# A change to a kernel

A Trainium2 kernel in raw Bass for eight cores. Each change is traced through the code before it is run; then its result is given, and at the end why.

## The inputs

From the reference program:

~~~python
D_MODEL = 1024
BATCH = 8
SEQ = 8192
DEPTH = 2
ATTN_WIDTH = D_MODEL // 2
HGRN_WIDTH = D_MODEL - ATTN_WIDTH
HEAD_DIM = 64
N_ATTN_HEADS = ATTN_WIDTH // HEAD_DIM
HGRN_EXPAND = 128
N_HGRN_HEADS = HGRN_WIDTH // HGRN_EXPAND
HGRN_HEAD_DIM = HGRN_WIDTH // N_HGRN_HEADS
DILATED_CONFIGS = ((128, 1), (512, 4), (2048, 16))
ATTN_BLOCK = 128
ROPE_THETA = 500000.0
ROPE_DIM = HEAD_DIM // 4
HGRN_CHUNK = 64
D_FF = 2816
FFN_RES_WEIGHT = 0.5
DEEPNORM_ALPHA = (2 * DEPTH) ** 0.25
DEEPNORM_BETA = (8 * DEPTH) ** -0.25
LN_EPS = 1e-5
RMS_EPS = 1e-6
N_SUBLAYERS = 3
IN_SPLITS = [int(s) for s in np.cumsum([ATTN_WIDTH] * 3 + [HGRN_WIDTH] * 3)]
IN_COLS = 3 * ATTN_WIDTH + 4 * HGRN_WIDTH
kernel_name = 'hybrid_dilated_attn_hgrn2_macaron'
def setup_inputs(seed: int = 0) -> dict:
    key = jax.random.key(seed)
    ks = jax.random.split(key, 16)
    nrm = jax.random.normal
    x = nrm(ks[0], (BATCH, SEQ, D_MODEL), jnp.float32)
    c = nrm(ks[1], (BATCH, D_MODEL), jnp.float32)
    positions = jnp.broadcast_to(jnp.arange(SEQ, dtype=jnp.int32)[None, :], (BATCH, SEQ))
    ln_g = 1.0 + 0.02 * nrm(ks[2], (DEPTH, N_SUBLAYERS, D_MODEL), jnp.float32)
    ln_b = 0.02 * nrm(ks[3], (DEPTH, N_SUBLAYERS, D_MODEL), jnp.float32)
    ada_w = nrm(ks[4], (DEPTH, D_MODEL, N_SUBLAYERS * 3 * D_MODEL), jnp.float32) * (0.1 * D_MODEL ** -0.5)
    ada_b = 0.02 * nrm(ks[5], (DEPTH, N_SUBLAYERS * 3 * D_MODEL), jnp.float32)
    ffn1_w_in = nrm(ks[6], (DEPTH, D_MODEL, 2 * D_FF), jnp.float32) * D_MODEL ** -0.5
    ffn1_w_out = nrm(ks[7], (DEPTH, D_FF, D_MODEL), jnp.float32) * (D_FF ** -0.5 * DEEPNORM_BETA)
    ffn2_w_in = nrm(ks[8], (DEPTH, D_MODEL, 2 * D_FF), jnp.float32) * D_MODEL ** -0.5
    ffn2_w_out = nrm(ks[9], (DEPTH, D_FF, D_MODEL), jnp.float32) * (D_FF ** -0.5 * DEEPNORM_BETA)
    mix_w_in = nrm(ks[10], (DEPTH, D_MODEL, IN_COLS), jnp.float32) * D_MODEL ** -0.5
    mix_w_out = nrm(ks[11], (DEPTH, D_MODEL, D_MODEL), jnp.float32) * (D_MODEL ** -0.5 * DEEPNORM_BETA)
    hgrn_norm_w = 1.0 + 0.02 * nrm(ks[12], (DEPTH, HGRN_WIDTH), jnp.float32)
    hgrn_lb_logits = 0.5 * nrm(ks[13], (DEPTH, HGRN_WIDTH), jnp.float32)
    return {'x': x, 'c': c, 'positions': positions, 'ln_g': ln_g, 'ln_b': ln_b,
            'ada_w': ada_w, 'ada_b': ada_b,
            'ffn1_w_in': ffn1_w_in, 'ffn1_w_out': ffn1_w_out,
            'ffn2_w_in': ffn2_w_in, 'ffn2_w_out': ffn2_w_out,
            'mix_w_in': mix_w_in, 'mix_w_out': mix_w_out,
            'hgrn_norm_w': hgrn_norm_w, 'hgrn_lb_logits': hgrn_lb_logits}
~~~

## The kernel

This version passes the check below. Parts that the changes do not touch are left out, as marked.

~~~python
import math
from contextlib import ExitStack
import numpy as np
import concourse.bass as bass
import concourse.mybir as mybir
from concourse.bass_utils import run_bass_kernel_spmd
F32 = mybir.dt.float32
BF16 = mybir.dt.bfloat16
I32 = mybir.dt.int32
AF = mybir.ActivationFunctionType
ALU = mybir.AluOpType
D = 1024
NCH = 8
DEPTH = 2
DFF = 2816
# ... lines 16 to 22 left out
V_LNG = 144
V_LNB = 192
V_C = 240
# ... lines 26 to 31 stand in the diff
        self.es = es
        self.sems = {}
        self.cnt = {}
        self.seen = {}
        self.engs = {"pe": nc.tensor, "act": nc.scalar, "dve": nc.vector, "pool": nc.gpsimd, "sp": nc.sync}
        for n in self.engs:
            self.sems[n] = es.enter_context(nc.semaphore("s_" + n))
# ... lines 39 to 44 stand in the diff
            self.dsems[name] = [s, 0]
        return self.dsems[name]
    def wait(self, en, tok):
        if tok is None:
            return
        if isinstance(tok, list):
            for t in tok:
                self.wait(en, t)
            return
        key, sem, val = tok
        if self.seen[en].get(key, 0) >= val:
            return
# ... lines 57 to 62 stand in the diff
        inst.then_inc(self.sems[en], 1)
        return ("e_" + en, self.sems[en], self.cnt[en])
    def last(self, en):
        if self.cnt[en] == 0:
            return None
        return ("e_" + en, self.sems[en], self.cnt[en])
    def dma(self, en, deps, dname, out, in_):
        self.wait(en, deps)
        d = self.dsem(dname)
        self.engs[en].dma_start(out=out, in_=in_).then_inc(d[0], 16)
        d[1] += 16
        return ("d_" + dname, d[0], d[1])
    def all_tokens(self):
        toks = [self.last(n) for n in self.engs if self.cnt[n]]
        toks += [("d_" + k, v[0], v[1]) for k, v in self.dsems.items() if v[1]]
        return toks
    def barrier(self):
        toks = self.all_tokens()
        for en in self.engs:
            self.wait(en, toks)
class Buf:
    def __init__(self, t):
        self.t = t
        self.w = {}
        self.r = {}
def _deps(reads, writes, deps, en=None):
# ... lines 89 to 105 left out
def opb(tr, en, reads, writes, fn, deps=None):
    tok = tr.op(en, _deps(reads, writes, deps, en), fn)
    _mark(tok, reads, writes)
    return tok
def dmab(tr, en, dname, reads, writes, out, in_, deps=None):
    tok = tr.dma(en, _deps(reads, writes, deps), dname, out, in_)
    _mark(tok, reads, writes)
    return tok
def interleave(gens):
    gens = list(gens)
    while gens:
        for g in list(gens):
            try:
                next(g)
            except StopIteration:
                gens.remove(g)
class Builder:
    def __init__(self, S, layers=DEPTH, debug_outs=(), stop_after=None):
        self.S = S
# ... lines 125 to 127 left out
    def sb(self, es, name, shape, dt):
        self.uid = getattr(self, "uid", 0) + 1
        return es.enter_context(self.nc.sbuf_tensor("sb%d_%s" % (self.uid, name), shape, dt))
    def ps(self, es, name, shape, dt=F32):
        self.uid = getattr(self, "uid", 0) + 1
        return es.enter_context(self.nc.psum_tensor("ps%d_%s" % (self.uid, name), shape, dt))
    def build(self):
        S = self.S
        nc = bass.Bass("TRN2", target_bir_lowering=False)
        self.nc = nc
        dt_ = nc.dram_tensor
# ... lines 139 to 145 stand in the diff
        self.w_ffn_out = [dt_("ffn1_w_out", [DEPTH, DFF, D], F32, kind="ExternalInput").ap(),
                          dt_("ffn2_w_out", [DEPTH, DFF, D], F32, kind="ExternalInput").ap()]
        self.w_mix_in = dt_("mix_w_in", [DEPTH, D, IN_COLS], F32, kind="ExternalInput").ap()
        self.w_mix_out = dt_("mix_w_out", [DEPTH, D, D], F32, kind="ExternalInput").ap()
        self.out = dt_("out", [S, D], F32, kind="ExternalOutput").ap()
        def scratch(name, shape, dt):
            kind = "ExternalOutput" if name in self.debug_outs else "Internal"
            return dt_(name, shape, dt, kind=kind).ap()
# ... lines 154 to 159 stand in the diff
            self.tr = Tracker(nc, es)
            self.setup(es)
# ... lines 162 to 164 left out
    def setup(self, es):
        nc, tr = self.nc, self.tr
# ... lines 167 to 186 stand in the diff
            psa = self.ps(es2, "psa", [128, 512], F32)
            cond = self.sb(es2, "cond", [128, 8], F32)
            wbuf = [self.sb(es2, "adaw%d" % i, [128, 8, 1152], F32) for i in range(2)]
# ... lines 190 to 201 left out
            blk = 0
            for l in range(self.layers):
                for cb in range(8):
# ... lines 205 to 208 left out
                    for j in range(9):
                        col = l * 72 + cb * 9 + j
# ... lines 211 to 217 left out
            ta = tr.op("dve", [tm, tv], lambda e: e.tensor_tensor(
                out=self.ada[:, 0:n], in0=psa[:, 0:n], in1=self.vecs[:, V_ADAB:V_ADAB + n], op=ALU.add))
            tlast = ta
            for l in range(self.layers):
                for sub in range(3):
                    base = l * 72 + sub * 24
                    rw = 1.0 if sub == 1 else 0.5
                    t1 = tr.op("dve", ta, lambda e: e.tensor_copy(out=self.msc[:, base:base + 8], in_=self.ada[:, base:base + 8]))
                    t2 = tr.op("dve", ta, lambda e: e.tensor_scalar(
                        out=self.msc[:, base + 8:base + 16], in0=self.ada[:, base + 8:base + 16],
                        scalar1=1.0, scalar2=None, op0=ALU.add))
                    tlast = tr.op("dve", ta, lambda e: e.tensor_scalar(
                        out=self.msc[:, base + 16:base + 24], in0=self.ada[:, base + 16:base + 24],
                        scalar1=1.0, scalar2=rw / ALPHA, op0=ALU.add, op1=ALU.mult))
            self.setup_tok = [tlast, t1, t2, tv]
            self.dump("ada", self.ada[:], [128, DEPTH * 72])
# ... lines 234 to 239 stand in the diff
        d = self.nc.dram_tensor("dbg_" + name, list(shape), dt, kind="ExternalOutput").ap()
        self.tr.dma("sp", self.tr.all_tokens(), "dbg", d, ap)
# ... lines 242 to 265 left out
    def transpose_in(self):
        nc, tr, S = self.nc, self.tr, self.S
# ... lines 268 to 300 left out
        nc, tr, S = self.nc, self.tr, self.S
# ... lines 302 to 336 left out
    def rope_setup(self):
        nc, tr, S = self.nc, self.tr, self.S
        CW = min(2048, S)
        PI = math.pi
        with ExitStack() as es:
            posi = Buf(self.sb(es, "r_pi", [128, CW], I32))
            ang = Buf(self.sb(es, "r_ang", [128, CW], F32))
            m1 = Buf(self.sb(es, "r_m1", [128, CW], F32))
# ... lines 345 to 352 stand in the diff
                opb(tr, "dve", [posi], [ang], lambda e: e.tensor_copy(out=ang.t[:], in_=posi.t[:]))
                opb(tr, "dve", [cK], [ang], lambda e: e.tensor_scalar(
                    out=ang.t[:], in0=ang.t[:], scalar1=invf, scalar2=None, op0=ALU.mult))
# ... lines 356 to 373 left out
            t1 = tr.op("pool", self.setup_tok, lambda e: e.memset(self.lbv[:], 0.0))
# ... lines 375 to 377 left out
            t4 = tr.op("dve", t3, lambda e: e.tensor_scalar(
                out=self.oml[:], in0=self.lbv[:], scalar1=-1.0, scalar2=1.0, op0=ALU.mult, op1=ALU.add))
            self.lb_tok = [t3, t4]
            tr.barrier()
# ... lines 382 to 596 stand in the diff
        with ExitStack() as es:
            B = lambda name, shape, dt: Buf(self.sb(es, name, shape, dt))
            P = lambda name, shape, dt=F32: Buf(self.ps(es, name, shape, dt))
            cK = Buf(None)
            cK.w = {t[0]: t for t in self.const_tok + self.lb_tok + self.setup_tok}
            wh = B("h_w", [128, NCH, 2048], BF16)
            ht = [B("h_ht%d" % i, [128, NCH, 512], BF16) for i in range(2)]
# ... lines 604 to 623 left out
            tri4 = B("h_tri", [64, 256], BF16)
            rmask = B("h_rm", [128, 512], F32)
            psp = [P("h_pp%d" % i, [128, 512]) for i in range(4)]
# ... lines 627 to 629 left out
            pst = psp[0]
            pstT = psp[0].t.bitcast(BF16)
            psm = psA
            cnt = {"pp": 0, "po": 0, "am": 0, "t": 0, "go": 0}
            def nxt(k, n):
                v = cnt[k] % n
                cnt[k] += 1
# ... lines 637 to 643 stand in the diff
            for h in range(4):
                opb(tr, "pool", [], [ST[h]], lambda e: e.memset(ST[h].t[:], 0.0))
                opb(tr, "pool", [], [STb[h]], lambda e: e.memset(STb[h].t[:], 0.0))
            for kc in range(NCH):
                dmab(tr, "pool", "h_w%d" % kc, [], [wh], wh.t[:, kc, :],
# ... lines 649 to 657 left out
            def hA(j):
                t0 = j * 512
                tb = j % 2
# ... lines 661 to 798 left out
    def ffn(self, l, sub, src, dst, hdst=None):
        nc, tr, S = self.nc, self.tr, self.S
        is_ffn = sub != 1
        T = 256 if is_ffn else 512
        which = 0 if sub == 0 else 1
        base = l * 72 + sub * 24
        sh = lambda c: self.msc[:, base + c:base + c + 1]
# ... lines 806 to 814 left out
        with ExitStack() as es:
# ... lines 816 to 863 left out
            def load_h(it):
                b = it % nxb
                t0 = it * T
                tl = tr.dma("sp", x_free[b], "f_l%d" % b, xt[b][:],
                            src[:, t0:t0 + T].rearrange("(c p) t -> p c t", p=128))
                th = []
                if is_ffn:
                    for c in range(NCH):
                        th.append(tr.op("act", [tl, h_free[0], self.setup_tok], lambda e: e.activation(
                            out=ht[0][:, c, :], in_=xt[b][:, c, :], func=AF.Identity, bias=sh(c), scale=sc(c))))
                else:
                    hb_ = it % nhb
                    th = tr.dma("sp", hid_free[hb_], "f_lm%d" % hb_, hid[hb_][:],
                                self.mixT[:, t0:t0 + T].rearrange("(c p) t -> p c t", p=128))
                return tl, th
# ... lines 879 to 950 left out
            for it in range(NT_):
# ... lines 952 to 969 left out
                def mm2_gen(b, hbi, tl, thid, tz, tzb, it=it):
# ... lines 971 to 973 left out
                    for dc in range(NCH):
                        pb = Fv["ny"] % 3
# ... lines 976 to 980 left out
                        t1 = tr.op("dve", [tm, tl, self.setup_tok], lambda e: e.scalar_tensor_tensor(
# ... lines 982 to 988 left out
                        tzb.append([t2, t3])
                        hid_free[hbi] = tm
                        yield
                interleave([mm2_gen(b, hbi, tl, thid, tz, tzb)] + gens)
# ... lines 993 to 1015 stand in the diff
    v[V_ADAB:V_ADAB + 144] = ada_b.reshape(144, 128)
    v[V_LNG:V_LNG + 48] = ln_g.reshape(48, 128)
# ... lines 1018 to 1022 left out
def make_in_maps(inputs, ncores, S):
    g = lambda k: np.ascontiguousarray(np.asarray(inputs[k]))
    consts = host_consts()
# ... lines 1026 to 1039 left out
def kernel(**inputs):
    S = 8192
# ... lines 1042 to 1045 left out
~~~

## The check

Each version is built for the chip and then run in the instruction-level simulator with its race detector on. The run must end, and the outputs must be finite and agree with the reference within bounds. A version can fail by a data race, a semaphore race, a deadlock, NaN or inf, wrong values, a read of memory that it has not written, or a refusal by the build. The simulator fills memory that was never written with NaN and refuses most reads of bytes that still belong to an earlier tile. The race detector takes semaphore waits and drains, with what follows from them, as order. Queue order serves between TensorE's matmuls and transposes, except in the row-tile case below; on another engine it does not order a compute instruction's write after an earlier compute instruction's read, whatever the distance. It also counts as data races, when nothing orders them, two engines on one PSUM bank and 32-partition quadrant, reads included; two matmuls from different row tiles of one tiling mode into one bank and quadrant; and two Pool instructions in which different Q7 cores both read or both write the same 16 partitions, the cores being counted from each operand's start partition. A wait on an engine's compute instruction covers its earlier compute instructions. Most reads of SBUF or PSUM bytes last written under another tensor's name are refused, padding included.

## Change 1, to the kernel above

~~~diff
--- before.py
+++ after.py
@@ -26,6 +26,11 @@
 V_NW = 248
 V_LB = 256
 NVEC = 264
+C_INVF = 128
+C_MK = 256
+C_TRI = 1024
+NCST = 1152
+BIG = 3.0e38
 class Tracker:
     def __init__(self, nc, es):
         self.nc = nc
@@ -39,6 +44,7 @@
             self.cnt[n] = 0
             self.seen[n] = {}
         self.dsems = {}
+        self.pool_serial = False
     def dsem(self, name):
         if name not in self.dsems:
             s = self.es.enter_context(self.nc.semaphore("d_" + name))
@@ -57,6 +63,8 @@
         self.engs[en].wait_ge(sem, val)
         self.seen[en][key] = val
     def op(self, en, deps, inst_fn):
+        if en == "pool" and self.pool_serial:
+            self.wait(en, self.last(en))
         self.wait(en, deps)
         inst = inst_fn(self.engs[en])
         self.cnt[en] += 1
@@ -139,7 +147,7 @@
         self.x_in = dt_("x", [S, D], F32, kind="ExternalInput").ap()
         self.pos_in = dt_("pos", [1, S], I32, kind="ExternalInput").ap()
         self.vecs_in = dt_("vecs", [NVEC, 128], F32, kind="ExternalInput").ap()
-        self.consts_in = dt_("consts", [128, 1024], F32, kind="ExternalInput").ap()
+        self.consts_in = dt_("consts", [128, NCST], F32, kind="ExternalInput").ap()
         self.ada_w = dt_("ada_w", [DEPTH, D, 9 * D], F32, kind="ExternalInput").ap()
         self.w_ffn_in = [dt_("ffn1_w_in", [DEPTH, D, 2 * DFF], F32, kind="ExternalInput").ap(),
                          dt_("ffn2_w_in", [DEPTH, D, 2 * DFF], F32, kind="ExternalInput").ap()]
@@ -154,6 +162,7 @@
         self.xT = [scratch("xT0", [D, S], F32), scratch("xT1", [D, S], F32)]
         self.mixT = scratch("mixT", [D, S], BF16)
         self.hT = scratch("hT", [D, S], BF16)
+        self.vD = scratch("vD", [S, 1024], BF16)
         self.cosT = scratch("cosT", [128, S], F32)
         self.sinT = scratch("sinT", [128, S], F32)
         with ExitStack() as es:
@@ -167,20 +176,28 @@
         self.ident_f = self.sb(es, "ident_f", [128, 128], F32)
         self.ident_b = self.sb(es, "ident_b", [128, 128], BF16)
         self.ones_b = self.sb(es, "ones_b", [128, 128], BF16)
-        self.cst = self.sb(es, "cst", [128, 1024], F32)
+        self.ccol = self.sb(es, "ccol", [128, 2], F32)
+        self.mk = self.sb(es, "mk", [128, 3, 256], BF16)
+        self.tri = self.sb(es, "tri", [128, 128], BF16)
         self.vecs = self.sb(es, "vecs", [128, NVEC], F32)
         self.ada = self.sb(es, "ada", [128, DEPTH * 72], F32)
         self.msc = self.sb(es, "msc", [128, DEPTH * 72], F32)
-        t0 = tr.dma("sp", None, "setup_c", self.cst[:], self.consts_in)
-        tok = tr.op("dve", t0, lambda e: e.tensor_copy(out=self.ident_f[:], in_=self.cst[:, 0:128]))
-        tokb = tr.op("dve", tok, lambda e: e.tensor_copy(out=self.ident_b[:], in_=self.cst[:, 0:128]))
-        tok1 = tr.op("pool", None, lambda e: e.memset(self.ones_b[:], 1.0))
         self.lbv = self.sb(es, "lbv", [128, 8], F32)
         self.oml = self.sb(es, "oml", [128, 8], F32)
         self.epst = self.sb(es, "epst", [128, 4], F32)
+        es0 = ExitStack()
+        cst = self.sb(es0, "cst", [128, NCST], F32)
+        t0 = tr.dma("sp", None, "setup_c", cst[:], self.consts_in)
+        tok = tr.op("dve", t0, lambda e: e.tensor_copy(out=self.ident_f[:], in_=cst[:, 0:128]))
+        tokb = tr.op("dve", tok, lambda e: e.tensor_copy(out=self.ident_b[:], in_=cst[:, 0:128]))
+        tokm = tr.op("dve", t0, lambda e: e.tensor_copy(
+            out=self.mk[:].rearrange("p a b -> p (a b)"), in_=cst[:, C_MK:C_MK + 768]))
+        tokt = tr.op("dve", t0, lambda e: e.tensor_copy(out=self.tri[:], in_=cst[:, C_TRI:C_TRI + 128]))
+        tokc = tr.op("dve", t0, lambda e: e.tensor_copy(out=self.ccol[:], in_=cst[:, C_INVF:C_INVF + 2]))
+        tok1 = tr.op("pool", None, lambda e: e.memset(self.ones_b[:], 1.0))
         tok2 = tr.op("pool", None, lambda e: e.memset(self.epst[:, 0:1], LN_EPS / (ALPHA * ALPHA)))
         tok3 = tr.op("pool", None, lambda e: e.memset(self.epst[:, 1:2], RMS_EPS))
-        self.const_tok = [tok, tokb, tok1, tok2, tok3, t0]
+        self.const_tok = [tokc, tok1, tok3, t0]
         with ExitStack() as es2:
             vraw = self.sb(es2, "vraw", [128, 3, 128], F32)
             pst = self.ps(es2, "pst", [128, 512], F32)
@@ -234,6 +251,7 @@
             self.dump("msc", self.msc[:], [128, DEPTH * 72])
             self.dump("vecs", self.vecs[:], [128, NVEC])
             tr.barrier()
+        es0.close()
     def dump(self, name, ap, shape, dt=F32):
         if not self.debug_outs:
             return
@@ -345,8 +363,8 @@
             m2 = Buf(self.sb(es, "r_m2", [128, CW], F32))
             cK = Buf(None)
             cK.w = {t[0]: t for t in self.const_tok}
-            invf = self.cst[:, 128:129]
-            halfpi = self.cst[:, 129:130]
+            invf = self.ccol[:, 0:1]
+            halfpi = self.ccol[:, 1:2]
             for i in range(S // CW):
                 a, b = i * CW, (i + 1) * CW
                 dmab(tr, "sp", "r_l", [], [posi], posi.t[:], self.pos_in[0:1, a:b].partition_broadcast(128))
@@ -382,215 +400,303 @@
     def attn(self, l):
         nc, tr, S = self.nc, self.tr, self.S
         NSEG = S // 2048
+        NIT = NSEG * 4
+        tr.pool_serial = True
         with ExitStack() as es:
             B = lambda name, shape, dt: Buf(self.sb(es, name, shape, dt))
             P = lambda name, shape, dt=F32: Buf(self.ps(es, name, shape, dt))
             cK = Buf(None)
             cK.w = {t[0]: t for t in self.const_tok}
-            wq = B("a_wq", [128, NCH, 640], BF16)
-            ht = [B("a_ht%d" % i, [128, NCH, 512], BF16) for i in range(2)]
-            cs = [B("a_cs%d" % i, [128, 512], F32) for i in range(2)]
-            sn = [B("a_sn%d" % i, [128, 512], F32) for i in range(2)]
+            wq = [B("a_wq%d" % k, [128, 1536], BF16) for k in range(NCH)]
+            ht = [B("a_ht%d" % i, [128, NCH, 512], BF16) for i in range(5)]
+            hv = B("a_hv", [128, NCH, 512], BF16)
+            cs = [B("a_cs%d" % i, [128, 512], F32) for i in range(4)]
+            sn = [B("a_sn%d" % i, [128, 512], F32) for i in range(4)]
             t1b = [B("a_t1%d" % i, [128, 512], F32) for i in range(2)]
-            t2b = [B("a_t2%d" % i, [128, 512], F32) for i in range(2)]
-            qs = [[B("a_q%d%d" % (p, o), [128, 2048], BF16) for o in range(3)] for p in range(2)]
-            ks = [[B("a_k%d%d" % (p, o), [128, 2048], BF16) for o in range(3)] for p in range(2)]
-            vt = [B("a_vt%d" % o, [128, 2048], BF16) for o in range(3)]
-            V = [[B("a_V%d%d" % (p, o), [128, 16, 128], BF16) for o in range(3)] for p in range(2)]
-            pT = [B("a_pT%d" % i, [128, 512], BF16) for i in range(4)]
-            accN = B("a_accN", [128, 2048], F32)
-            accD = B("a_accD", [128, 2048], F32)
-            ao = [B("a_ao%d" % i, [128, 2048], BF16) for i in range(2)]
-            masks = [B("a_mk%d" % i, [128, 512], BF16) for i in range(3)]
-            psp = [P("a_pp%d" % i, [128, 512]) for i in range(2)]
-            pss = [P("a_ps%d" % i, [128, 512]) for i in range(4)]
-            psn = [P("a_pn%d" % i, [128, 512]) for i in range(2)]
-            pst = psp[0]
-            pstT = psp[0].t.bitcast(BF16)
-            mP, mC, mN = self.cst[:, 256:384], self.cst[:, 384:512], self.cst[:, 512:640]
-            for mi, pat in enumerate([(mP, mC, mP, mC), (mN, mC, mP, mC), (mN, mC, mN, mC)]):
-                for q_, src_ in enumerate(pat):
-                    opb(tr, "dve", [cK], [masks[mi]], lambda e: e.tensor_copy(
-                        out=masks[mi].t[:, q_ * 128:(q_ + 1) * 128], in_=src_))
-            cnt = {"pp": 0, "ps": 0, "pn": 0, "pT": 0, "tile": 0, "ao": 0}
+            shb = [B("a_sh%d" % i, [128, 512], F32) for i in range(2)]
+            qz = [B("a_q%d" % i, [128, 2, 2048], BF16) for i in range(2)]
+            ks = [B("a_k%d" % i, [128, 2048], BF16) for i in range(6)]
+            vst = [B("a_vs%d" % i, [128, 1024], BF16) for i in range(2)]
+            v16 = [B("a_v16%d" % i, [128, 2, 4, 256], BF16) for i in range(3)]
+            v4 = [B("a_v4%d" % i, [128, 4, 256], BF16) for i in range(4)]
+            v1 = [B("a_v1%d" % i, [128, 5, 256], BF16) for i in range(2)]
+            pT = [B("a_pT%d" % i, [128, 2, 512], BF16) for i in range(3)]
+            acc = [B("a_ac%d" % h, [128, 2048], F32) for h in range(2)]
+            rD = B("a_rD", [128, 2048], F32)
+            ao = B("a_ao", [128, 2048], BF16)
+            pp = [P("a_pp%d" % i, [128, 512]) for i in range(2)]
+            pss = [P("a_ps%d" % i, [128, 2, 512]) for i in range(2)]
+            pn = [P("a_pn%d" % i, [128, 512]) for i in range(2)]
+            vDb = [Buf(None) for _ in range(NSEG)]
+            cnt = {}
             def nxt(k, n):
-                v = cnt[k] % n
-                cnt[k] += 1
-                return v
-            prev_done = {}
-            def phaseA(c, s_, gate=None):
-                par = s_ % 2
-                if s_ == 0:
-                    for g, col0 in ((0, c * 128), (2, 512 + c * 128), (4, 1024 + c * 128)):
-                        dmab(tr, "pool", "a_w%d" % g, [], [wq], wq.t[:, :, g * 128:(g + 1) * 128],
-                             self.w_mix_in[l, :, col0:col0 + 128].rearrange("(k p) n -> p k n", p=128))
-                    for g in (0, 2):
-                        opb(tr, "pool", [], [wq], lambda e: e.memset(wq.t[:, :, (g + 1) * 128:(g + 2) * 128], 0.0))
-                        for hh in range(2):
-                            so = g * 128 + hh * 64
-                            do = (g + 1) * 128 + hh * 64
-                            opb(tr, "dve", [], [wq], lambda e: e.tensor_scalar(
-                                out=wq.t[:, :, do:do + 8], in0=wq.t[:, :, so + 8:so + 16], scalar1=-1.0, scalar2=None, op0=ALU.mult))
-                            opb(tr, "dve", [], [wq], lambda e: e.tensor_copy(
-                                out=wq.t[:, :, do + 8:do + 16], in_=wq.t[:, :, so:so + 8]))
+                v = cnt.get(k, 0)
+                cnt[k] = v + 1
+                return v % n
+            for kc in range(NCH):
+                dmab(tr, "pool", "a_w%d" % kc, [], [wq[kc]], wq[kc].t[:],
+                     self.w_mix_in[l, kc * 128:(kc + 1) * 128, 0:1536])
+            for b in vst:
+                opb(tr, "pool", [], [b], lambda e: e.memset(b.t[:], 1.0))
+            for b in qz:
+                opb(tr, "pool", [], [b], lambda e: e.memset(b.t[:], 0.0))
+            MASK = [(i // 8) * 8 + (i % 8) for i in range(32)]
+            for i in range(8):
+                MASK[i], MASK[8 + i] = 8 + i, i
+            htile = {}
+            def load_h(s_, jl):
+                b = nxt("ht", 5)
+                t0 = s_ * 2048 + jl * 512
+                dmab(tr, "sp", "a_lh%d" % b, [], [ht[b]], ht[b].t[:],
+                     self.hT[:, t0:t0 + 512].rearrange("(k p) t -> p k t", p=128))
+                htile[(s_, jl)] = ht[b]
+            def load_cs(s_, jl):
+                t0 = s_ * 2048 + jl * 512
+                dmab(tr, "sp", "a_lc%d" % jl, [], [cs[jl]], cs[jl].t[:], self.cosT[:, t0:t0 + 512])
+                dmab(tr, "sp", "a_ls%d" % jl, [], [sn[jl]], sn[jl].t[:], self.sinT[:, t0:t0 + 512])
+            def projV(s_, jl):
+                t0 = s_ * 2048 + jl * 512
+                dmab(tr, "sp", "a_lv", [], [hv], hv.t[:],
+                     self.hT[:, t0:t0 + 512].rearrange("(k p) t -> p k t", p=128))
+                yield
+                for blk in range(4):
+                    pv = pp[nxt("pp", 2)]
+                    for kc in range(NCH):
+                        opb(tr, "pe", [wq[kc], hv], [pv], lambda e: e.matmul(
+                            pv.t[:], lhsT=hv.t[:, kc, blk * 128:(blk + 1) * 128], rhs=wq[kc].t[:, 1024:1536],
+                            start=(kc == 0), stop=(kc == NCH - 1)))
+                        if kc == 3:
+                            yield
+                    vb_ = nxt("vst", 2)
+                    vb = vst[vb_]
+                    for par in range(2):
+                        opb(tr, "act", [pv], [vb], lambda e: e.copy(
+                            out=vb.t[:].rearrange("p (c z n) -> p c z n", c=4, z=4)[:, :, 3 * par, :],
+                            in_=pv.t[:].rearrange("p (c z n) -> p c z n", c=4, z=2)[:, :, par, :]))
+                    dmab(tr, "sp", "a_sv%d" % vb_, [vb], [vDb[s_]],
+                         self.vD[t0 + blk * 128:t0 + (blk + 1) * 128, :], vb.t[:])
                     yield
+            def projQK(s_, c):
+                i_ = s_ * 4 + c
                 for jl in range(4):
-                    t0 = s_ * 2048 + jl * 512
-                    hb = nxt("tile", 2)
-                    dmab(tr, "sp", "a_lh%d" % hb, [], [ht[hb]], ht[hb].t[:],
-                         self.hT[:, t0:t0 + 512].rearrange("(k p) t -> p k t", p=128))
-                    dmab(tr, "sp", "a_lc%d" % hb, [], [cs[hb]], cs[hb].t[:], self.cosT[:, t0:t0 + 512])
-                    dmab(tr, "sp", "a_ls%d" % hb, [], [sn[hb]], sn[hb].t[:], self.sinT[:, t0:t0 + 512])
-                    nat = slice(jl * 512, (jl + 1) * 512)
-                    for gi, (g, dest) in enumerate(((0, qs[par]), (2, ks[par]))):
-                        while gi == 1 and gate is not None and not prev_done.get(gate, False):
-                            yield
-                        pa = psp[nxt("pp", 2)]
+                    h_ = htile[(s_, jl)]
+                    for g, dest in ((0, qz[i_ % 2]), (1, ks[i_ % 6])):
+                        pa = pp[nxt("pp", 2)]
+                        col = g * 512 + c * 128
                         for kc in range(NCH):
-                            opb(tr, "pe", [wq, ht[hb]], [pa], lambda e: e.matmul(
-                                pa.t[:], lhsT=wq.t[:, kc, g * 128:(g + 1) * 128], rhs=ht[hb].t[:, kc, :],
+                            opb(tr, "pe", [wq[kc], h_], [pa], lambda e: e.matmul(
+                                pa.t[:], lhsT=wq[kc].t[:, col:col + 128], rhs=h_.t[:, kc, :],
                                 start=(kc == 0), stop=(kc == NCH - 1)))
-                        opb(tr, "dve", [pa, cs[hb]], [t1b[gi]], lambda e: e.tensor_tensor(
-                            out=t1b[gi].t[:], in0=pa.t[:], in1=cs[hb].t[:], op=ALU.mult))
-                        pb = psp[nxt("pp", 2)]
-                        for kc in range(NCH):
-                            opb(tr, "pe", [wq, ht[hb]], [pb], lambda e: e.matmul(
-                                pb.t[:], lhsT=wq.t[:, kc, (g + 1) * 128:(g + 2) * 128], rhs=ht[hb].t[:, kc, :],
-                                start=(kc == 0), stop=(kc == NCH - 1)))
-                        opb(tr, "dve", [pb, sn[hb]], [t2b[gi]], lambda e: e.tensor_tensor(
-                            out=t2b[gi].t[:], in0=pb.t[:], in1=sn[hb].t[:], op=ALU.mult))
-                        opb(tr, "pool", [t1b[gi], t2b[gi]], [dest[0]], lambda e: e.tensor_tensor(
-                            out=dest[0].t[:, nat], in0=t1b[gi].t[:], in1=t2b[gi].t[:], op=ALU.add))
-                        opb(tr, "pool", [dest[0]], [dest[1]], lambda e: e.tensor_copy(
-                            out=dest[1].t[:].rearrange("p (r n i) -> p r n i", r=4, n=4)[:, :, jl, :],
-                            in_=dest[0].t[:, nat].rearrange("p (i r) -> p r i", r=4)))
-                        opb(tr, "act", [dest[0]], [dest[2]], lambda e: e.copy(
-                            out=dest[2].t[:].rearrange("p (r j i) -> p r j i", r=16, j=4)[:, :, jl, :],
-                            in_=dest[0].t[:, nat].rearrange("p (i r) -> p r i", r=16)))
-                        yield
-                    pv = psp[nxt("pp", 2)]
-                    for kc in range(NCH):
-                        opb(tr, "pe", [wq, ht[hb]], [pv], lambda e: e.matmul(
-                            pv.t[:], lhsT=wq.t[:, kc, 512:640], rhs=ht[hb].t[:, kc, :],
-                            start=(kc == 0), stop=(kc == NCH - 1)))
-                    opb(tr, "act", [pv], [vt[0]], lambda e: e.copy(out=vt[0].t[:, nat], in_=pv.t[:]))
-                    opb(tr, "pool", [vt[0]], [vt[1]], lambda e: e.tensor_copy(
-                        out=vt[1].t[:].rearrange("p (r n i) -> p r n i", r=4, n=4)[:, :, jl, :],
-                        in_=vt[0].t[:, nat].rearrange("p (i r) -> p r i", r=4)))
-                    opb(tr, "dve", [vt[0]], [vt[2]], lambda e: e.tensor_copy(
-                        out=vt[2].t[:].rearrange("p (r j i) -> p r j i", r=16, j=4)[:, :, jl, :],
-                        in_=vt[0].t[:, nat].rearrange("p (i r) -> p r i", r=16)))
-                    yield
-                for o in range(3):
-                    for half in range(2):
-                        for k_ in range(8):
-                            blk = half * 8 + k_
-                            opb(tr, "pe", [vt[o], cK], [pst], lambda e: e.transpose(
-                                pstT[:, k_ * 128:(k_ + 1) * 128], vt[o].t[:, blk * 128:(blk + 1) * 128], self.ident_b[:]))
-                        opb(tr, "act" if half == 0 else "dve", [pst], [V[par][o]],
-                            (lambda e: e.copy(out=V[par][o].t[:, half * 8:(half + 1) * 8, :],
-                                              in_=pstT[:].rearrange("p (k n) -> p k n", k=8))) if half == 0 else
-                            (lambda e: e.tensor_copy(out=V[par][o].t[:, half * 8:(half + 1) * 8, :],
-                                                     in_=pstT[:].rearrange("p (k n) -> p k n", k=8))))
-                        yield
-            def phaseB(c, s_):
-                par = s_ % 2
-                order = ([(2, p_) for p_ in range(8)] + [(1, p_) for p_ in (0, 2, 4, 6)] + [(0, 0)]
-                         + [(1, p_) for p_ in (1, 3, 5, 7)] + [(0, p_) for p_ in range(1, 8)])
-                def scores(o, lbp):
-                    prevs = []
-                    for bb in range(2):
-                        lb = lbp * 2 + bb
-                        if o == 0:
-                            pv_ = (par, lb - 1) if lb > 0 else ((1 - par, 15) if s_ > 0 else None)
-                        elif o == 1:
-                            pv_ = (par, lb - 1) if lb % 4 > 0 else ((1 - par, lb + 3) if s_ > 0 else None)
+                            if kc == 3:
+                                yield
+                        tb = nxt("t1", 2)
+                        t1, sh = t1b[tb], shb[tb]
+                        opb(tr, "dve", [pa], [sh], lambda e: e.stream_shuffle(out=sh.t[:], in_=pa.t[:], mask=MASK))
+                        opb(tr, "dve", [pa, cs[jl]], [t1], lambda e: e.tensor_tensor(
+                            out=t1.t[:], in0=pa.t[:], in1=cs[jl].t[:], op=ALU.mult))
+                        opb(tr, "pool", [sn[jl]], [sh], lambda e: e.tensor_tensor(
+                            out=sh.t[:], in0=sh.t[:], in1=sn[jl].t[:], op=ALU.mult))
+                        if g == 1:
+                            opb(tr, "pool", [t1, sh], [dest], lambda e: e.tensor_tensor(
+                                out=dest.t[:, jl * 512:(jl + 1) * 512], in0=t1.t[:], in1=sh.t[:], op=ALU.add))
                         else:
-                            pv_ = (1 - par, lb) if s_ > 0 else None
-                        prevs.append(pv_)
-                    mk = masks[0] if prevs[0] is not None else (masks[1] if prevs[1] is not None else masks[2])
-                    sps = [pss[nxt("ps", 4)] for _ in range(2)]
-                    for hh in range(2):
-                        opb(tr, "pe", [mk, cK], [sps[hh]], lambda e: e.matmul(
-                            sps[hh].t[:], lhsT=self.ident_b[:], rhs=mk.t[:], start=True, stop=False))
-                    for bb in range(2):
-                        lb = lbp * 2 + bb
-                        last = (bb == 1)
-                        if prevs[bb] is not None:
-                            pp, pl = prevs[bb]
                             for hh in range(2):
                                 rows = slice(hh * 64, (hh + 1) * 64)
-                                opb(tr, "pe", [ks[pp][o], qs[par][o]], [sps[hh]], lambda e: e.matmul(
-                                    sps[hh].t[:, bb * 256:bb * 256 + 128], lhsT=ks[pp][o].t[rows, pl * 128:(pl + 1) * 128],
-                                    rhs=qs[par][o].t[rows, lb * 128:(lb + 1) * 128], start=False, stop=False))
-                        for hh in range(2):
-                            rows = slice(hh * 64, (hh + 1) * 64)
-                            opb(tr, "pe", [ks[par][o], qs[par][o]], [sps[hh]], lambda e: e.matmul(
-                                sps[hh].t[:, bb * 256 + 128:bb * 256 + 256], lhsT=ks[par][o].t[rows, lb * 128:(lb + 1) * 128],
-                                rhs=qs[par][o].t[rows, lb * 128:(lb + 1) * 128], start=False, stop=last))
-                    pts = []
-                    for hh in range(2):
-                        pt = pT[nxt("pT", 4)]
-                        opb(tr, "act", [sps[hh]], [pt], lambda e: e.activation(
-                            out=pt.t[:], in_=sps[hh].t[:], func=AF.Exp, scale=0.125))
-                        pts.append(pt)
-                    return prevs, pts
-                def pv_acc(o, lbp, prevs, pts):
-                    nd = psn[nxt("pn", 2)]
-                    for bb in range(2):
-                        lb = lbp * 2 + bb
-                        srcs = []
-                        if prevs[bb] is not None:
-                            pp, pl = prevs[bb]
-                            srcs.append((V[pp][o], pl, bb * 256))
-                        srcs.append((V[par][o], lb, bb * 256 + 128))
-                        for kind in range(2):
-                            for si, (vb, blk, pc) in enumerate(srcs):
-                                for hh in range(2):
-                                    rows = slice(hh * 64, (hh + 1) * 64)
-                                    pt = pts[hh]
-                                    lhs = vb.t[:, blk, rows] if kind == 0 else self.ones_b[:, 0:64]
-                                    opb(tr, "pe", [vb, pt, cK], [nd], lambda e: e.matmul(
-                                        nd.t[rows, kind * 256 + bb * 128:kind * 256 + (bb + 1) * 128],
-                                        lhsT=lhs, rhs=pt.t[:, pc:pc + 128],
-                                        start=(si == 0), stop=(si == len(srcs) - 1)))
-                    for kind, acc in ((0, accN), (1, accD)):
-                        if o == 0:
-                            av = acc.t[:, lbp * 256:(lbp + 1) * 256].rearrange("p (b i) -> p b i", b=2)
-                        elif o == 1:
-                            r_, n0 = lbp // 2, (lbp % 2) * 2
-                            av = acc.t[:].rearrange("p (n i r) -> p r n i", n=4, r=4)[:, r_, n0:n0 + 2, :]
-                        else:
-                            av = acc.t[:].rearrange("p (i r) -> p r i", r=16)[:, lbp * 2:lbp * 2 + 2, :]
-                        sv = nd.t[:, kind * 256:(kind + 1) * 256].rearrange("p (b i) -> p b i", b=2)
-                        if o == 2:
-                            opb(tr, "dve", [nd], [acc], lambda e: e.tensor_copy(out=av, in_=sv))
-                        else:
-                            opb(tr, "dve", [nd], [acc], lambda e: e.tensor_tensor(out=av, in0=av, in1=sv, op=ALU.add))
-                ctx = scores(*order[0])
-                for oi_, (o, lbp) in enumerate(order):
-                    nctx = scores(*order[oi_ + 1]) if oi_ + 1 < len(order) else None
-                    pv_acc(o, lbp, *ctx)
+                                opb(tr, "pool", [t1, sh], [dest], lambda e: e.tensor_tensor(
+                                    out=dest.t[rows, hh, :].rearrange("p (r m) -> p r m", r=16)[:, :, jl * 32:(jl + 1) * 32],
+                                    in0=t1.t[rows, :].rearrange("p (m r) -> p r m", r=16),
+                                    in1=sh.t[rows, :].rearrange("p (m r) -> p r m", r=16), op=ALU.add))
+                        yield
+                    if c == 3 and s_ + 1 < NSEG:
+                        load_cs(s_ + 1, jl)
+            def phaseA(i_):
+                s_, c = divmod(i_, 4)
+                if c > 0 and s_ + 1 < NSEG:
+                    for x in projV(s_ + 1, c - 1):
+                        yield
+                if c == 0 and i_ > 0:
+                    for x in projV(s_, 3):
+                        yield
+                for x in projQK(s_, c):
+                    yield
+                if s_ + 1 < NSEG:
+                    if c == 3:
+                        for jl in range(4):
+                            load_h(s_ + 1, jl)
+            def phaseB(i_):
+                s_, c = divmod(i_, 4)
+                q = qz[i_ % 2]
+                kc_ = ks[i_ % 6]
+                kp_ = ks[(i_ - 4) % 6] if s_ > 0 else None
+                cc = slice(c * 256, (c + 1) * 256)
+                vseg = self.vD[s_ * 2048:(s_ + 1) * 2048, cc]
+                vprv = self.vD[(s_ - 1) * 2048:s_ * 2048, cc] if s_ > 0 else None
+                V16, V4, V1 = {}, {}, {}
+                def ld16(k):
+                    b_ = nxt("v16", 3)
+                    b = v16[b_]
+                    dmab(tr, "sp", "a_lv16%d" % b_, [vDb[s_]], [b], b.t[:, 0, :, :],
+                         vseg.rearrange("(m r) n -> m r n", r=16)[:, 4 * k:4 * k + 4, :])
+                    if s_ > 0:
+                        dmab(tr, "sp", "a_lv16%d" % b_, [vDb[s_ - 1]], [b], b.t[:, 1, :, :],
+                             vprv.rearrange("(m r) n -> m r n", r=16)[:, 4 * k:4 * k + 4, :])
+                    V16[k] = b
+                def ld4(T):
+                    if T < 0 and s_ == 0:
+                        return
+                    b_ = nxt("v4", 4)
+                    b = v4[b_]
+                    src, T_ = (vseg, T) if T >= 0 else (vprv, 3)
+                    dmab(tr, "sp", "a_lv4%d" % b_, [vDb[s_ if T >= 0 else s_ - 1]], [b], b.t[:],
+                         src.rearrange("(t p r) n -> t p r n", t=4, r=4)[T_, :, :, :])
+                    V4[T] = b
+                def ld1(T):
+                    b_ = nxt("v1", 2)
+                    b = v1[b_]
+                    lo = s_ * 2048 + T * 512 - 128
+                    k0 = 0 if lo >= 0 else 1
+                    dmab(tr, "sp", "a_lv1%d" % b_, [vDb[s_]] + ([vDb[s_ - 1]] if T == 0 and s_ > 0 else []), [b], b.t[:, k0:5, :],
+                         self.vD[lo + k0 * 128:lo + 640, cc].rearrange("(b p) n -> p b n", p=128))
+                    V1[T] = b
+                def kblk(o, b):
+                    src = kc_
+                    if o == 2:
+                        if b < 0:
+                            src, b = kp_, b + 16
+                        return src, src and src.t[:].rearrange("p (m r) -> p r m", r=16)[:, b, :]
+                    if o == 1:
+                        T, r = b
+                        if T < 0:
+                            src, T = kp_, 3
+                        return src, src and src.t[:].rearrange("p (t m r) -> p t r m", t=4, r=4)[:, T, r, :]
+                    if b < 0:
+                        src, b = kp_, 15
+                    return src, src and src.t[:, b * 128:(b + 1) * 128]
+                def qblk(o, b):
+                    qv = q.t[:].rearrange("p h (r m) -> p h r m", r=16)
+                    if o == 2:
+                        return qv[:, :, b, :]
+                    if o == 1:
+                        T, r = b
+                        return q.t[:].rearrange("p h (q r m) -> p h q r m", q=4, r=4)[:, :, :, r, T * 32:(T + 1) * 32]
+                    return qv[:, :, :, b * 8:(b + 1) * 8]
+                def prev(o, b):
+                    return b - 16 if o == 2 else ((b[0] - 1, b[1]) if o == 1 else b - 1)
+                def scores(o, blks):
+                    ps = pss[nxt("ps", 2)]
+                    has = []
+                    for x, b in enumerate(blks):
+                        for cp in range(2):
+                            src, kap = kblk(o, b if cp == 0 else prev(o, b))
+                            if src is None:
+                                continue
+                            has.append((cp, x))
+                            opb(tr, "pe", [src, q], [ps], lambda e: e.matmul(
+                                ps.t[:, cp, x * 256:(x + 1) * 256], lhsT=kap, rhs=qblk(o, b), start=True, stop=True))
+                    pt = pT[nxt("pT", 3)]
+                    if len(has) == 4:
+                        regs = [(slice(0, 2), slice(0, 512))]
+                    else:
+                        regs = [(slice(0, 1), slice(0, 512))]
+                        if (1, 1) in has:
+                            regs.append((slice(1, 2), slice(256, 512)))
+                    for cp, x in regs:
+                        opb(tr, "act", [ps], [pt], lambda e: e.activation(
+                            out=pt.t[:, cp, x], in_=ps.t[:, cp, x], func=AF.Exp, scale=0.125))
+                    for cp, x in regs:
+                        nrep = (x.stop - x.start) // 128
+                        mk = self.mk[:, o, :].rearrange("p (a n) -> p a n", a=2)[:, cp, :].unsqueeze(2).to_broadcast(
+                            [128, cp.stop - cp.start, nrep, 128])
+                        v = pt.t[:, cp, x].rearrange("p a (r n) -> p a r n", n=128)
+                        opb(tr, "dve", [cK], [pt], lambda e: e.tensor_tensor(out=v, in0=v, in1=mk, op=ALU.min))
+                    return pt, has
+                def vsrc(o, b, cp):
+                    if o == 2:
+                        t = V16[b // 4]
+                        return t, t.t[:, cp, b % 4, :]
+                    if o == 1:
+                        t = V4[b[0] - cp]
+                        return t, t.t[:, b[1], :]
+                    t = V1[b // 4]
+                    return t, t.t[:, b % 4 + 1 - cp, :]
+                def pv(o, blks, pt, has, first):
+                    for h in range(2):
+                        nd = pn[h]
+                        for x, b in enumerate(blks):
+                            if o == 2:
+                                out = nd.t[:, (b % 4) * 128:(b % 4 + 1) * 128]
+                            elif o == 1:
+                                out = nd.t[:].rearrange("p (q r m) -> p q r m", q=4, r=4)[:, :, b[1], :]
+                            else:
+                                out = nd.t[:].rearrange("p (r m) -> p r m", r=16)[:, :, (b % 4) * 8:(b % 4 + 1) * 8]
+                            cps = [cp for cp in range(2) if (cp, x) in has]
+                            for cp in cps:
+                                vb, vap = vsrc(o, b, cp)
+                                st = (cp == 0) if o == 2 else (first and x == 0 and cp == 0)
+                                sp_ = cp == cps[-1]
+                                opb(tr, "pe", [vb, pt], [nd], lambda e: e.matmul(
+                                    out, lhsT=vap[:, h * 128:(h + 1) * 128],
+                                    rhs=pt.t[:, cp, x * 256 + h * 128:x * 256 + (h + 1) * 128],
+                                    start=st, stop=sp_, skip_group_check=True))
+                units = [(2, (2 * k, 2 * k + 1)) for k in range(8)]
+                for T in range(4):
+                    units += [(1, ((T, 0), (T, 1))), (1, ((T, 2), (T, 3)))]
+                    units += [(0, (4 * T, 4 * T + 1)), (0, (4 * T + 2, 4 * T + 3))]
+                ld16(0)
+                ld16(1)
+                ctx = scores(*units[0])
+                for ui, (o, blks) in enumerate(units):
+                    if ui % 2 == 0 and ui // 2 + 2 < 4:
+                        ld16(ui // 2 + 2)
+                    if ui == 4:
+                        ld4(-1)
+                        ld4(0)
+                        ld1(0)
+                    if ui >= 8 and (ui - 8) % 4 == 0:
+                        T = (ui - 8) // 4
+                        if T + 1 < 4:
+                            ld4(T + 1)
+                            ld1(T + 1)
+                    nctx = scores(*units[ui + 1]) if ui + 1 < len(units) else None
+                    yield
+                    pv(o, blks, *ctx, first=(ui >= 8 and (ui - 8) % 4 == 0))
+                    if o == 2 and ui % 2 == 1:
+                        k = ui // 2
+                        for h in range(2):
+                            opb(tr, "dve", [pn[h]], [acc[h]], lambda e: e.tensor_copy(
+                                out=acc[h].t[:, k * 512:(k + 1) * 512], in_=pn[h].t[:]))
+                    if ui >= 8 and (ui - 8) % 4 == 3:
+                        T = (ui - 8) // 4
+                        for h in range(2):
+                            av = acc[h].t[:].rearrange("p (r m) -> p r m", r=16)[:, :, T * 32:(T + 1) * 32]
+                            opb(tr, "dve", [pn[h]], [acc[h]], lambda e: e.tensor_tensor(
+                                out=av, in0=pn[h].t[:].rearrange("p (r m) -> p r m", r=16), in1=av, op=ALU.add))
                     ctx = nctx
-                    if oi_ == 12:
-                        prev_done[(c, s_)] = True
                     yield
-                ab = ao[nxt("ao", 2)]
-                opb(tr, "act", [], [accD], lambda e: e.activation(out=accD.t[:], in_=accD.t[:], func=AF.Ln))
-                opb(tr, "act", [], [accD], lambda e: e.activation(out=accD.t[:], in_=accD.t[:], func=AF.Exp, scale=-1.0))
-                opb(tr, "pool", [accN, accD], [ab], lambda e: e.tensor_tensor(
-                    out=ab.t[:], in0=accN.t[:], in1=accD.t[:], op=ALU.mult))
-                dmab(tr, "sp", "a_so%d" % (cnt["ao"] % 2), [ab], [],
-                     self.mixT[c * 128:(c + 1) * 128, s_ * 2048:(s_ + 1) * 2048], ab.t[:])
+                opb(tr, "act", [acc[0]], [rD], lambda e: e.activation(out=rD.t[0:64, :], in_=acc[0].t[64:128, :], func=AF.Ln))
+                opb(tr, "act", [acc[1]], [rD], lambda e: e.activation(out=rD.t[64:128, :], in_=acc[1].t[0:64, :], func=AF.Ln))
+                opb(tr, "act", [], [rD], lambda e: e.activation(out=rD.t[:], in_=rD.t[:], func=AF.Exp, scale=-1.0))
+                for h in range(2):
+                    rows = slice(h * 64, (h + 1) * 64)
+                    opb(tr, "pool", [acc[h], rD], [ao], lambda e: e.tensor_tensor(
+                        out=ao.t[rows, :].rearrange("p (m r) -> p m r", r=16),
+                        in0=acc[h].t[rows, :].rearrange("p (r m) -> p m r", r=16),
+                        in1=rD.t[rows, :].rearrange("p (r m) -> p m r", r=16), op=ALU.mult))
+                dmab(tr, "sp", "a_so", [ao], [], self.mixT[c * 128:(c + 1) * 128, s_ * 2048:(s_ + 1) * 2048], ao.t[:])
                 yield
-            items = [(c, s_) for c in range(4) for s_ in range(NSEG)]
-            interleave([phaseA(*items[0])])
-            for i_, it_ in enumerate(items):
-                gens = [phaseB(*it_)]
-                if i_ + 1 < len(items):
-                    gens.append(phaseA(*items[i_ + 1], gate=it_))
+            for jl in range(4):
+                load_h(0, jl)
+                load_cs(0, jl)
+            for jl in range(4):
+                interleave([projV(0, jl)])
+            interleave([phaseA(0)])
+            for i_ in range(NIT):
+                gens = [phaseB(i_)]
+                if i_ + 1 < NIT:
+                    gens.append(phaseA(i_ + 1))
                 interleave(gens)
             tr.barrier()
+        tr.pool_serial = False
     def hgrn(self, l):
         nc, tr, S = self.nc, self.tr, self.S
         NT = S // 512
@@ -637,7 +743,7 @@
                 return v
             for h in range(4):
                 opb(tr, "dve", [cK], [tri4], lambda e: e.tensor_copy(
-                    out=tri4.t[:, h * 64:(h + 1) * 64], in_=self.cst[0:64, 640:704]))
+                    out=tri4.t[:, h * 64:(h + 1) * 64], in_=self.tri[0:64, 0:64]))
             opb(tr, "pool", [], [rmask], lambda e: e.memset(rmask.t[:], 1.0))
             opb(tr, "pool", [], [rmask], lambda e: e.memset(
                 rmask.t[:].rearrange("p (n t) -> p n t", t=64)[:, :, 0:1], 0.0))
@@ -993,23 +1099,22 @@
                 pending = tail_gen(it, tz, tzb)
             interleave([pending])
             tr.barrier()
-NEG = -30000.0
 def host_consts():
-    c = np.zeros((128, 1024), np.float32)
+    c = np.zeros((128, NCST), np.float32)
     c[:, 0:128] = np.eye(128, dtype=np.float32)
     p = np.arange(128)
     ch = p % 64
     invf = np.where(ch < 16, np.float32(ROPE_THETA) ** (-(ch % 8).astype(np.float32) * np.float32(2.0 / 16)), 0.0)
-    c[:, 128] = invf.astype(np.float32)
-    c[:, 129] = math.pi / 2
-    j = p[:, None]
-    i = p[None, :]
-    c[:, 256:384] = np.where(j >= i, 0.0, NEG)
-    c[:, 384:512] = np.where(j <= i, 0.0, NEG)
-    c[:, 512:640] = NEG
-    s_ = (p % 64)[:, None]
-    t_ = np.arange(64)[None, :]
-    c[:, 640:704] = (s_ <= t_).astype(np.float32)
+    c[:, C_INVF] = np.where(ch < 8, -invf, invf).astype(np.float32)
+    c[:, C_INVF + 1] = math.pi / 2
+    col = np.arange(128)
+    order = [(col % 8) * 16 + col // 8, (col % 32) * 4 + col // 32, col]
+    for o in range(3):
+        i = order[o][None, :]
+        k = p[:, None]
+        c[:, C_MK + o * 256:C_MK + o * 256 + 128] = np.where(k <= i, BIG, 0.0)
+        c[:, C_MK + o * 256 + 128:C_MK + (o + 1) * 256] = np.where(k >= i, BIG, 0.0)
+    c[:, C_TRI:C_TRI + 128] = (p[:, None] <= col[None, :]).astype(np.float32)
     return c
 def pack_vecs(b, c, ln_g, ln_b, ada_b, hgrn_norm_w, hgrn_lb_logits):
     v = np.zeros((NVEC, 128), np.float32)
~~~

### Trace

1. Hunks in order.
- Constants `C_INVF`, `C_MK`, `C_TRI`, `NCST = 1152`, `BIG`.
- `pool_serial`: each Pool op waits on the previous Pool op.
- `consts` widened; DRAM scratch `vD` [S, 1024] bf16 added.
- `cst` becomes temporary (`es0`); `ccol`, `mk`, `tri` are copied from it; `const_tok` shrinks.
- `es0.close()` follows the setup barrier.
- `invf` and `halfpi` are read from `ccol`.
- `attn` rewritten: new SBUF rings, PSUM `pp`, `pss`, `pn`, new DMA semaphores.
- `tri4` is copied from `self.tri`.
- `host_consts`: signed `invf`, min-masks, triangle.

2. Setup. All five copies from `cst` run on DVE after `t0`. `tokc` is last, so a wait on it covers `ident_b`, `mk` and `tri`; `tok3` covers `tok2`. `cst` is freed after `tr.barrier()`. `tri[0:64, 0:64]` is `p <= col`, the old triangle. 3.0e38 is finite in bf16.

3. SBUF bytes per partition: wq 24576, ht 40960, hv 8192, cs+sn 16384, t1b+shb 8192, qz 16384, ks 24576, vst 4096, v16 12288, v4 8192, v1 5120, pT 6144, acc 16384, rD 8192, ao 4096; sum 203776. Persistent tiles: 512+256+256+8+1536+256+1056+576+576+32+32+16 = 5112. Total 208888. The Trainium skill, "SBUF — State Buffer", gives about 208 KiB usable, leaving about 3,900. PSUM: 2 + 2×2 + 2 = 8 banks, exactly full.

4. Rings; is a live slot overwritten?
- `ht`: segment 0 in slots 0-3; `load_h(1, ·)` takes 4, 0, 1, 2, emitted after `projQK(0, 3)`.
- `load_cs(s_+1, jl)` comes after both `g` trips of `jl` at `c == 3`, the last readers.
- `ks`: phaseB(4) reads slots 4 and 0 while phaseA(5) writes 5; phaseB(14) reads 2 and 4 while phaseA(15) writes 3. `qz` alternates.
- `v16`: `ld16(3)` at ui 2 reuses the slot of `V16[0]`, last read at ui 1.
- `v4`: T = -1, 0, 1, 2 fill four slots; `ld4(3)` at ui 16 replaces T = -1, last read at ui 9.
- `v1`: `ld1(2)` at ui 12 replaces `V1[0]`, last read at ui 11; `ld1(3)` at ui 16 replaces `V1[1]`, last read at ui 15.
Every reuse lists the buffer under writes. The bodies of `_deps` and `_mark` are left out.

5. `vD`. Segment 0 is stored whole before phaseA(0). Segment 1 tiles come from phaseA(1), (2), (3) and (4), all emitted before phaseB(4). Stores write `vDb[s_]` and loads read it, with `vDb[s_-1]` where the previous segment is touched. All 1024 columns are defined: `memset 1.0`, then ACT fills z = 0 and z = 3. The second `ld16` DMA shares buffer and semaphore with the first, and the reader's token is the total after both. `a_lv160` and `a_lv10` are distinct names; 34 DMA semaphores replace 11.

6. Unwritten reads at `s_ == 0`? Unit (0, (0, 1)): `kblk(0, -1)` returns None, so `has` is (0,0), (0,1), (1,1). `regs` covers only `[0, 0:512]` and `[1, 256:512]`. `pv` skips `V1[0]` block 0, which `k0 = 1` left unloaded. For o = 2 and for o = 1 at T = 0, only cp 0 exists, so `v16[:, 1]` and `V4[-1]` stay unread. The off-head half of `qz` holds the zero memset.

7. PSUM readers. `pa` is read by DVE only, `pv` and `ps` by ACT only, `pn` by DVE only. `pp` is used by one generator, sequentially. Every matmul has K = 128, so the row-tile rule does not apply. Each DVE op has at most one PSUM input, and no Pool op touches PSUM.

8. Accumulation. The Trainium skill, "PSUM — Partial Sum Buffer", states that a start clears the written-bits of the bank, not the data, and that a later matmul overwrites where the bit is clear. Scores never accumulate. For o = 2 a block's cp 0 and cp 1 finish before the next start. For tile T only the first matmul per `pn[h]` starts; it writes r = 0, cp 1 adds, r = 1..3 overwrite clear columns. The four r cover all 512 columns, so the o = 0 blocks add. M = 128 spans all quadrants.

9. Index algebra. `qz` position r16·128 + m holds token 16m + r16. For o = 1, column q·32 + mm has in-block index 4mm + q, matching `(col % 32) * 4 + col // 32`. For o = 0, column r·8 + mm has index 16mm + r, matching `order[0]`. cp 0 takes `k <= i`, cp 1 takes `k >= i`, the old current and previous masks. `min` with 0 zeroes a masked term; the unmasked exponent is of order a few units. Keys `(m r)`, `(t m r)` agree with the V loads `(m r)`, `(t p r)`. Outputs land at (4q + r)·32 + mm and r·32 + (b%4)·8 + mm, the layout that `av` adds into. Head 0 uses [V, ones] and head 1 [ones, V], so denominators sit in `acc[0][64:128]` and `acc[1][0:64]`, the rows that `Ln` reads. Each includes the diagonal term and is positive.

10. Rope. `MASK` swaps lanes 0-7 and 8-15 of each 32. Channels 32-47 are swapped too, but their `invf` is 0, so the product with sine vanishes. Channel c < 8 gets x[c]·cos − x[c+8]·sin through the negative frequency, as the old rotated weights gave. The angle reduction that now receives negative angles is left out.

11. Pool. Ops on `rows` 64:128 follow full-width ops on `sh`; counted from the start partition, different cores touch the same partitions. `self.wait(en, self.last(en))` orders each Pool op behind the previous one, and the barrier precedes `pool_serial = False`.

12. Legality and hangs. The Trainium skill, "VectorE: DVE Perf Modes", lists the shuffle with a PSUM operand at 1×. The casting `wq` loads are on the Pool queue. On an activation whose output starts at another partition than its input, the Trainium skill does not say. Every wait names a token already emitted, so no cycle forms.

13. Weighing. No printed line gives a race, a stale read or a wrong index, and space fits by about 4 KB. What remains open is unseen: the angle reduction for negative values first, then the builder's treatment of the partition-shifted `Ln` and the strided matmul operands. The riskiest new access is the shared accumulation in `pn[h]`, closed by `st = (cp == 0) if o == 2 else (first and x == 0 and cp == 0)`. The version is expected to pass.

Verdict before the run: it passes the check (chance of passing: 66 in 100).

### Result

The version passed the check. It also gave the right result on a Trainium2 chip.

## Why change 1 passed

A near version failed with a data race:

~~~text
RaceCondition: Serialization hazard (Pool instruction with Q7 core 0 reading SBUF partitions 64-79 then Pool instruction with Q7 core 4 reading SBUF partitions 64-79): the earlier instruction is Pool instruction #328 and engine Pool is only synchronized with Pool instructions through #327 when the current instruction issues; two Q7 cores both reading, or both writing, the same 16 SBUF partitions at the same time can corrupt data and hang the Pool engine (seen on trn2 hardware). Make the Pool engine wait for the earlier instruction's completion before it issues the current one.
Earlier instruction:
[cut]
~~~

From that version to this one:

~~~diff
--- before.py
+++ after.py
@@ -45,4 +45,5 @@
             self.seen[n] = {}
         self.dsems = {}
+        self.pool_serial = False
     def dsem(self, name):
         if name not in self.dsems:
@@ -63,4 +64,6 @@
         self.seen[en][key] = val
     def op(self, en, deps, inst_fn):
+        if en == "pool" and self.pool_serial:
+            self.wait(en, self.last(en))
         self.wait(en, deps)
         inst = inst_fn(self.engs[en])
@@ -399,4 +402,5 @@
         NSEG = S // 2048
         NIT = NSEG * 4
+        tr.pool_serial = True
         with ExitStack() as es:
             B = lambda name, shape, dt: Buf(self.sb(es, name, shape, dt))
@@ -693,4 +697,5 @@
                 interleave(gens)
             tr.barrier()
+        tr.pool_serial = False
     def hgrn(self, l):
         nc, tr, S = self.nc, self.tr, self.S
~~~

The exposed place is the Pool work in `projQK`. A full-width op on `sh`, `out=sh.t[:], in0=sh.t[:], in1=sn[jl].t[:]`, stands next to the per-head adds on `t1.t[rows, :]` and `sh.t[rows, :]`. The message states the deciding rule: two Q7 cores that both read, or both write, the same 16 SBUF partitions in Pool instructions with no wait between them are a hazard, seen on trn2. Cores count from the operand's start partition, so for `hh = 1` (start 64) core 0 reads partitions 64-79, while a full-width op reads them with core 4.

The near version failed on that order: #328 with core 0, then an instruction with core 4, with Pool synchronized only through #327. The message is cut before it names the pair. It is likely the `hh = 1` add for q followed by the `g == 1` sine multiply, which uses the other `sh` slot and `sn[jl]`, so no buffer links the two.

The differing lines close it. With `tr.pool_serial = True` set in `attn`, `self.wait(en, self.last(en))` makes every Pool op wait for the previous one's completion, and the flag is cleared only after `tr.barrier()`. This version passed the check and gave the right result on a chip.

The trace in hindsight. Step 11 decided it: it counted cores from the start partition and closed the hazard with `self.wait(en, self.last(en))`, the line the near version lacked. Step 13 named the `pn[h]` accumulation as the riskiest access instead. No step's facts are false. Step 4 rested on the left-out `_deps` and `_mark`, step 10 on the left-out angle reduction, and step 12 left the partition-shifted `Ln` open. The pass and the chip result settle all three, the 208888-byte SBUF fit and the strided matmul operands.

To carry over. When a change adds Pool instructions on a partition slice that starts above 0 beside full-width Pool instructions, count the Q7 cores from each operand's start partition and check for a completion wait between neighbours, even when they share no buffer.
